# A change to a kernel

A Trainium2 kernel in raw Bass. Each change is traced through the code before it is run; then its result is given, and at the end why.

## The inputs

From the reference program:

~~~python
D_MODEL = 1024
BATCH = 1
SEQ = 128
DEPTH = 2
DEC_BATCH = 1
DEC_SEQ = 256
PAST_LEN = 128
GRID_W = 64
Q_BLOCK = 128
ROPE_BASE = 10000.0
EPS = 1e-6
N_EVEN = (DEPTH + 1) // 2
N_ODD = DEPTH // 2
CONV_CH = D_MODEL // 2
CONV_WIDTH = 31
CONV_PAD = CONV_WIDTH // 2
MLA_HEADS = 8
MLA_NOPE = 64
MLA_ROPE = 32
MLA_QK = MLA_NOPE + MLA_ROPE
MLA_V = 64
MLA_Q_RANK = 384
MLA_KV_RANK = 256
EVEN_IN = 2 * CONV_CH + MLA_Q_RANK + MLA_KV_RANK + MLA_ROPE
EVEN_OUT = CONV_CH + MLA_HEADS * MLA_V
DIFF_HEADS = 8
DIFF_DK = 64
DIFF_DV = 2 * DIFF_DK
DIFF_OUT = DIFF_HEADS * DIFF_DV
N_GROUPS = 4
EXPERTS_PER_GROUP = 8
N_EXPERTS = N_GROUPS * EXPERTS_PER_GROUP
TOP_K_IN_GROUP = 2
EXPERT_FF = 256
kernel_name = "hybrid_diffusion_conv_mla_diffattn_hmoe_step"
~~~

The reference program's inputs, by name, type and shape:

~~~text
x_prompt: float32 [1, 128, 1024]
x_sample: float32 [1, 256, 1024]
cache_mla_ckv: float32 [1, 1, 128, 256]
cache_mla_krope: float32 [1, 1, 128, 32]
cache_diff_k: float32 [1, 1, 128, 8, 2, 64]
cache_diff_v: float32 [1, 1, 128, 8, 128]
c: float32 [1, 1024]
c_ctx: float32 [1024]
ada_w: float32 [2, 1024, 6144]
ada_b: float32 [2, 6144]
norm1_g: float32 [2, 1024]
norm2_g: float32 [2, 1024]
ev_w_in: float32 [1, 1024, 1696]
ev_conv_w: float32 [1, 31, 512]
ev_conv_b: float32 [1, 512]
ev_conv_ln_g: float32 [1, 512]
ev_conv_ln_b: float32 [1, 512]
ev_q_norm_g: float32 [1, 384]
ev_w_qb: float32 [1, 384, 768]
ev_kv_norm_g: float32 [1, 256]
ev_w_kvb: float32 [1, 256, 1024]
ev_qn_g: float32 [1, 96]
ev_kn_g: float32 [1, 96]
ev_w_o: float32 [1, 1024, 1024]
od_w_qkv: float32 [1, 1024, 3072]
od_qn_g: float32 [1, 64]
od_kn_g: float32 [1, 64]
od_lambda_q1: float32 [1, 64]
od_lambda_k1: float32 [1, 64]
od_lambda_q2: float32 [1, 64]
od_lambda_k2: float32 [1, 64]
od_subln_g: float32 [1, 128]
od_w_o: float32 [1, 1024, 1024]
moe_wg: float32 [2, 1024, 4]
moe_bg: float32 [2, 4]
moe_we: float32 [2, 1024, 32]
moe_be: float32 [2, 32]
moe_w_gate: float32 [2, 32, 1024, 256]
moe_w_up: float32 [2, 32, 1024, 256]
moe_w_down: float32 [2, 32, 256, 1024]
~~~

## The kernel

This version passes the check below. Parts that the changes do not touch are left out, as marked.

~~~python
import math
from contextlib import ExitStack
import numpy as np
import concourse.bass as bass
from concourse import mybir
ALU = mybir.AluOpType
ACT = mybir.ActivationFunctionType
AX = mybir.AxisListType
F32 = mybir.dt.float32
U32 = mybir.dt.uint32
I32 = mybir.dt.int32
P = 128
# ... lines 13 to 16 left out
TOK = CTX + LAT
NT = TOK // P
EPS = 1e-6
CH, TAPS = 512, 31
NCH, PADC = CH // P, TAPS // 2
QR, KVR, ROPE, NOPE, HEADS = 384, 256, 32, 64, 8
QK = NOPE + ROPE
EVEN_IN = 2 * CH + QR + KVR + ROPE
REST = QR + KVR + ROPE
DK, DV = 64, 128
NG, EPG, NE, FF = 4, 8, 32, 256
ROWS = 64
ROUNDS = TOK // ROWS
PAIRS = 2 * TOK
# ... lines 31 to 36 left out
SLOT = 2048
CONVW = PADC + CTX + PADC + LAT + PADC
CONVO = CTX + PADC + LAT
# ... lines 40 to 60 left out
class PsumGroups:
    def __init__(self, start=0):
        self.names, self.at, self.reader, self.count = [], {}, [], []
        self.read = {"v": 0, "s": 0}
        self.filled_count, self.own_sem = [], {}
    def add(self, name, reader, own=None):
        self.at[name] = len(self.names)
        if own:
            self.own_sem[name] = own
        self.filled_count.append((self.filled_count[-1] if self.filled_count else 0) + (0 if own else 1))
        self.names.append(name)
        self.reader.append(reader)
        self.read[reader] += 1
        self.count.append(self.read[reader])
def attention_units(l):
# ... lines 76 to 82 stand in the diff
    n = len(attention_units(l))
    width, lag = ((1, 2), (2, 1))[l]
    for s in range(n // width + lag + 1):
        def units(behind):
            return [u for u in range(width * (s - behind), width * (s - behind) + width) if 0 <= u < n]
        yield (units(0), units(lag), units(lag + 1),
               ADA_AT_STEP.get(s) if l == 0 else None, ADA_AT_STEP.get(s - ADA_LAG) if l == 0 else None,
               [what for what, at in CONV_AT_STEP.items() if l == 0 and at == s])
def output_heads():
    steps = list(attention_steps(1))
    last_of = {(2 * NT * (h + 1) - 1): h for h in range(HEADS)}
    yield None
    for work in steps:
        yield next((last_of[u] for u in work[2] if u in last_of), None)
TURNED_READERS = ("sss", "ssv")
def psum_order():
# ... lines 99 to 104 left out
    for s in range(2):
        g.add(("ada", 0, s), "s")
        g.add(("adaT", 0, s), "v")
    for l in range(DEPTH):
        if l == 0:
            for i, (kind, js) in enumerate(IN_BLOCKS):
# ... lines 111 to 116 left out
                if i - 1 in ADA_AFTER_BLOCK:
                    g.add(("adaT",) + ADA_AFTER_BLOCK[i - 1], "v")
                if i in ADA_AFTER_BLOCK:
                    g.add(("ada",) + ADA_AFTER_BLOCK[i], "s")
# ... lines 121 to 140 left out
        for scores, turned, outs, sums, columns, conv in attention_steps(l):
# ... lines 142 to 147 left out
            if sums:
                g.add(("ada",) + sums, "s")
            if columns:
                g.add(("adaT",) + columns, "v")
            if "mean" in conv:
                g.add("conv_mean", "v")
            if "var" in conv:
                g.add("conv_var", "s")
        for j in range((NCH, KD)[l]):
            g.add(("oT", l, j), "s")
        g.add(("shift_row", l), "v")
        g.add(("shift_logits", l), "v")
        for c in range(KD):
            g.add(("out", l, c), "v")
            if c == 3:
                g.add(("sumsq", l, 1), "s", f"sumsq{l}_filled")
                g.add(("zc", l), "s", f"zc{l}_filled")
# ... lines 165 to 176 stand in the diff
            if i == 0:
                g.add(("first", l), "v")
    for b in range(2):
        for t in range(NT):
            g.add(("final", t, b), FINAL_READERS[b][t])
    return g
def weight_order():
    out = []
    def ada(l, s):
        for k in range(4):
            out.append((("ada", l, s, k), ("ada", l, s)))
    for l in range(DEPTH):
        if l == 0:
            ada(0, 0)
            for i, (kind, js) in enumerate(IN_BLOCKS):
# ... lines 192 to 195 left out
                if i in ADA_AFTER_BLOCK:
                    ada(*ADA_AFTER_BLOCK[i])
# ... lines 198 to 200 left out
            for s in sorted(ADA_AT_STEP):
                ada(*ADA_AT_STEP[s])
# ... lines 203 to 209 left out
def hybrid_trunk(nc, ins, tables, outs):
# ... lines 211 to 216 left out
    sorted_rows = nc.dram_tensor("sorted_rows", (PAIRS + ROWS, D), F32, kind="Internal").ap()
    with ExitStack() as ctx:
# ... lines 219 to 221 left out
        def sem(name):
            if name not in sems:
                sems[name] = ctx.enter_context(nc.semaphore(name))
            return sems[name]
# ... lines 226 to 231 left out
        a23 = sb("a23", [P, 8192])
# ... lines 233 to 236 left out
        a7 = sb("a7", [P, 1536 + NCH * CONVW])
# ... lines 238 to 275 left out
        beside_ring = [a23[:, SLOT * k:SLOT * k + SLOT] for k in range(4)]
# ... lines 277 to 281 left out
        glu_a = a6[:, 0:NCH * TOK].rearrange("p (c t) -> p c t", c=NCH)
        glu_g = a6[:, NCH * TOK:2 * NCH * TOK].rearrange("p (c t) -> p c t", c=NCH)
# ... lines 284 to 291 left out
        conv_acc = a3[:, 2048:2048 + NCH * CONVO].rearrange("p (c t) -> p c t", c=NCH)
# ... lines 293 to 295 left out
        uT = a7[:, NT * CH:NT * CH + NCH * CONVW].rearrange("p (c t) -> p c t", c=NCH)
# ... lines 297 to 305 left out
        sorted_in = [(a4, a5)[i // 3][:, i % 3 * D:(i % 3 + 1) * D] for i in range(PAIRS // P)]
        sortedT = a23[:, 0:KD * (PAIRS + ROWS)].rearrange("p (c r) -> p c r", c=KD)
# ... lines 308 to 318 left out
        conv_sq = a6[:, 0:NCH * CONVO].rearrange("p (c t) -> p c t", c=NCH)
# ... lines 320 to 323 left out
        for item in order:
            if item[0] == "experts":
                base_of[item[1]] = n
                n += 3 * NE
            else:
                piece_at[item[0]] = n
# ... lines 330 to 335 left out
        def slot_sem(i):
            return sem(f"slot{i % RING}_landed")
# ... lines 338 to 344 left out
        def is_filled(eng, name):
            if name in groups.own_sem:
                eng.wait_ge(sem(groups.own_sem[name]), 1)
            else:
                eng.wait_ge(sem("filled"), groups.filled_count[groups.at[name]])
# ... lines 350 to 373 left out
        def _(sp):
            def load_piece(i, src, width):
                sp.dma_start(slot(i)[:, 0:width].rearrange("p (k n) -> p k n", k=src.shape[1]), src).then_inc(slot_sem(i), 16)
            def free(i):
                if i >= RING and i - RING in last_reader:
                    is_filled(sp, last_reader[i - RING])
                elif i >= RING:
                    sp.wait_ge(sem("down_filled"), NE)
            def source(name):
                if name[0] == "ada":
                    _, l, s, k = name
                    return ada_w[l, 256 * k:256 * k + 256, D * s:D * s + D].rearrange("(k p) n -> p k n", p=P)
                if name[0] == "w_in":
                    b = name[1]
                    return w_in[0, :, 256 * b:min(256 * b + 256, EVEN_IN)].rearrange("(k p) n -> p k n", p=P)
                if name[0] == "w_qb":
                    return w_qb[0, :, 384 * name[1]:384 * name[1] + 384].rearrange("(k p) n -> p k n", p=P)
                if name[0] == "w_kvb":
                    return w_kvb[0].rearrange("(k p) n -> p k n", p=P)
                if name[0] == "w_qkv":
                    return w_qkv[0, :, 256 * name[1]:256 * name[1] + 256].rearrange("(k p) n -> p k n", p=P)
                w = (ev_wo, od_wo)[name[1]]
                return w[0, :, 256 * name[2]:256 * name[2] + 256].rearrange("(k p) n -> p k n", p=P)
            def expert_loads(l):
                def weights(n, t, steady, which=(0, 1, 2)):
                    for k in which:
                        w, used = ((e_gate, "gate_up_filled"), (e_up, "gate_up_filled"), (e_down, "down_filled"))[k]
                        i = expert_piece(l, n, k)
                        if steady:
                            sp.wait_ge(sem(used), BUFFERS * t + (NE * l + n - 1))
                        else:
                            free(i)
                        e = bass.ds(BUFFERS * t + n, 1)
# ... lines 407 to 412 stand in the diff
                weights(BUFFERS, 0, True, (0, 1))
                with sp.Fori(0, (NE - 2 * BUFFERS) // BUFFERS) as t:
                    for n in range(BUFFERS + 1, 2 * BUFFERS + 1):
                        weights(n, t, True, (0, 1))
                        weights(n - 1, t, True, (2,))
                weights(NE - 1, 0, True, (0, 1))
                weights(NE - 2, 0, True, (2,))
                weights(NE - 1, 0, True, (2,))
                def loads(j, e, i):
                    first = sp.value_load(starts[0:1, bass.ds(i + NE, 1)], min_val=0, max_val=PAIRS)
                    loaded = sem(f"further{l}_loaded")
                    if not (isinstance(i, int) and i == 0):
                        sp.wait_ge(sem(f"further{l}_added"), PAIR_ROUNDS * i)
                    sp.dma_start(te_further, sorted_rows[bass.ds(first, ROWS), :]).then_inc(loaded, 16)
                    for k, w in enumerate((e_gate, e_up, e_down)):
                        sp.dma_start(ring[:, k, :], w[l, bass.ds(e, 1)].rearrange("e (p k) n -> (e p) (k n)", p=P)).then_inc(loaded, 16)
                sp.wait_ge(sem("starts_ready"), l + 1)
                many = sp.value_load(overflow[0:1, l:l + 1], min_val=0, max_val=1)
                with sp.If(many > 0):
                    sp.wait_ge(sem("spread_added"), PAIR_ROUNDS * NE // 2 * (l + 1))
                    loads(0, 0, 0)
                    with sp.Fori(1, NE) as e:
                        loads(0, e, e)
                    with sp.Fori(1, ROUNDS - 1) as j:
# ... lines 437 to 442 stand in the diff
            sp.dma_start(packs[0:96, 0, :], ada_b.rearrange("l (n p) -> (l n) p", p=P)).then_inc(sem("vectors_loaded"), 16)
            sp.dma_start(packs[96:112, 0, :], n1g.rearrange("l (n p) -> (l n) p", p=P)).then_inc(sem("vectors_loaded"), 16)
            sp.dma_start(packs[112:128, 0, :], n2g.rearrange("l (n p) -> (l n) p", p=P)).then_inc(sem("vectors_loaded"), 16)
            at = 0
            for v in (ln_g[0], ln_b[0], qr_g[0], c_vec[0], c_ctx, sub_g[0]):
                k = v.shape[0] // P
                sp.dma_start(packs[at:at + k, 2, :], v.rearrange("(n p) -> n p", p=P)).then_inc(sem("vectors_loaded"), 16)
                at += k
            sp.dma_start(packs[0:124, 1, :], conv_w[0].rearrange("t (n p) -> (t n) p", p=P)).then_inc(sem("vectors_loaded"), 16)
# ... lines 452 to 461 stand in the diff
                    free(i)
                    if item[0] == ("w_in", 4):
                        is_filled(sp, ("xT", KD - 1))
                        sp.dma_start(ckv[:, 3, :], c_ckv[0, 0]).then_inc(sem("cache_loaded"), 16)
                        sp.dma_start(krope_c, c_krope[0, 0]).then_inc(sem("cache_loaded"), 16)
                    if item[0] == ("w_qkv", 4):
                        is_filled(sp, ("out", 0, 0))
                        sp.dma_start(k_o[:, 3, :], c_dk[0, 0].rearrange("p h m d -> p (h m d)")).then_inc(sem("cache_loaded"), 16)
                        sp.dma_start(v_o[:, 3, :], c_dv[0, 0].rearrange("p h d -> p (h d)")).then_inc(sem("cache_loaded"), 16)
                    load(item)
            for b in range(2):
                for t in range(NT):
                    is_read(sp, ("final", t, b))
                    dst = y_prompt[0] if t == 0 else y_sample[0, P * (t - 1):P * t, :]
                    sp.dma_start(dst[:, 512 * b:512 * b + 512], xout[:, t, 512 * b:512 * b + 512]).then_inc(sem("y_stored"), 16)
            sp.wait_ge(sem("y_stored"), 16 * 2 * NT)
        @block.tensor
        def _(pe):
# ... lines 480 to 485 left out
                    is_read(pe, groups.names[i - 8])
                return psum(name)
            def product(out, pairs, last=False, ready=None):
                for k, (lhsT, rhs) in enumerate(pairs):
                    if ready:
                        ready(k)
                    mm = pe.matmul(out, lhsT, rhs, start=(k == 0), stop=(k == len(pairs) - 1))
                if last:
                    mm.then_inc(sem("filled"), 1)
            def turn(out, parts):
                column = 0
                for part in parts:
                    r, w = part.shape[0], part.shape[1]
                    mm = pe.transpose(out[0:w, column:column + r], part, ident[0:r, 0:r])
# ... lines 500 to 507 stand in the diff
                return slot(i)
            def chunk_of_h(use):
                def ready(k):
                    pe.wait_ge(sem("h_lat_ready"), KD * use + k + 1)
                    pe.wait_ge(sem("h_ctx_ready"), KD * use + k + 1)
                return ready
            def ada_sums(l, s):
                out = opened(("ada", l, s))
                for k in range(0, KD, 2):
                    w = arrived("ada", l, s, k // 2).rearrange("p (k n) -> p k n", k=2)
                    for odd in range(2):
                        for half in range(2):
                            q = 32 * (2 * odd + half)
                            mm = pe.matmul(out[q:q + 32, :], condS[:, k + odd, :], w[:, odd, 512 * half:512 * half + 512],
                                           start=(k == 0), stop=(k == KD - 2), tile_position=(0, q))
                mm.then_inc(sem("filled"), 1)
            def ada_columns(l, s):
                out = opened(("adaT", l, s))
                is_read(pe, ("ada", l, s))
                for n in range(KD // 2):
                    mm = pe.transpose(out[:, P * n:P * n + P], ada_rows[:, P * n:P * n + P], ident[:, :])
                mm.then_inc(sem("filled"), 1)
# ... lines 530 to 548 left out
            def even_projections():
                for i, (kind, js) in enumerate(IN_BLOCKS):
# ... lines 551 to 562 left out
                    if i - 1 in ADA_AFTER_BLOCK:
                        ada_columns(*ADA_AFTER_BLOCK[i - 1])
                    if i in ADA_AFTER_BLOCK:
                        ada_sums(*ADA_AFTER_BLOCK[i])
# ... lines 567 to 591 left out
            def turned_heads(l):
                pe.wait_ge(sem("q_ready"), l + 1)
                for h in range(HEADS):
                    src = q_e[:, :, QK * h:QK * h + QK] if l == 0 else q_o[:, :, P * h:P * h + P]
                    turn(opened(("qT", l, h)), [src[:, t, :] for t in range(NT)])
# ... lines 597 to 600 left out
                for h in range(HEADS):
                    src = k_e[:, :, h, :] if l == 0 else k_o[:, :, P * h:P * h + P]
                    turn(opened(("kT", l, h)), [src[:, t, :] for t in range(4)])
            def attention(l):
# ... lines 605 to 607 left out
                for scores, turned, outs, sums, columns, conv in attention_steps(l):
# ... lines 609 to 628 left out
                    if sums:
                        ada_sums(*sums)
                    if columns:
                        ada_columns(*columns)
                    if "mean" in conv:
                        out = opened("conv_mean")
                        pe.wait_ge(sem("conv_ready"), 1)
                        product(out[:, 0:CONVO], [(ones[:, :], conv_acc[:, j, :]) for j in range(NCH)], True)
                    if "var" in conv:
                        out = opened("conv_var")
                        pe.wait_ge(sem("conv_squares"), NCH)
                        product(out[:, 0:CONVO], [(ones[:, :], conv_sq[:, j, :]) for j in range(NCH)], True)
            def mixer_out(l):
                order = [4, 5, 6, 7, 0, 1, 2, 3] if l == 0 else list(range(KD))
                def mixed(k):
                    c = order[k]
                    if l == 0 and c < NCH:
                        pe.wait_ge(sem("conv_out"), 2 * c + 2)
                    else:
                        is_read(pe, ("oT", l, c - NCH if l == 0 else c))
                if l == 0:
                    is_read(pe, ("o", l, NT * HEADS - 1))
                    for j in range(NCH):
                        turn(opened(("oT", l, j)), [o_e[:, t, P * j:P * j + P] for t in range(NT)])
                else:
                    for j in range(KD):
                        pe.wait_ge(sem("o_normed"), j + 1)
                        turn(opened(("oT", l, j)), [o_o[:, t, P * j:P * j + P] for t in range(NT)])
                out = opened(("shift_row", l))
                pe.wait_ge(sem("router_loaded"), 64)
                is_read(pe, ("adaT", l, 3))
# ... lines 660 to 679 left out
                    w = arrived("w_o", l, b).rearrange("p (k n) -> p k n", k=KD)
                    for c in range(2):
                        if b == 0 and c == 0:
                            first_out = opened(("shift_logits", l))
                            pe.wait_ge(sem("shift_row_ready"), l + 1)
                            product(first_out[:, 0:2 * (NG + NE)], [(ones[0:2, :], a4[0:2, 1516:1516 + 2 * (NG + NE)])], True)
                        product(opened(("out", l, 2 * b + c))[:, 0:TOK],
                                [(w[:, k, P * c:P * c + P], hT[:, k, :]) for k in order], True,
                                mixed if b == 0 and c == 0 else None)
                        if 2 * b + c in (3, 5, 7):
                            router_pair((2 * b + c - 3) // 2)
                router_pair(KD // 2 - 1)
            def routing(l):
                spread_rstd(l, 1)
# ... lines 694 to 699 stand in the diff
                        out = opened(("htok", l, t, b))
                        if t == 0:
                            ready(4 * b + 3)
                        turn(out, [hT[:, 4 * b + j, tile(t)] for j in range(4)])
                out = opened(("rank", l))
                pe.wait_ge(sem("chosen"), l + 1)
                m = rt[:, M_BOTH, :].rearrange("p (t e) -> p t e", t=NT)
# ... lines 707 to 715 stand in the diff
                        turn(opened(("sorted", l, i, b)), [sorted_in[i][:, c:D:KD] for c in range(4 * b, 4 * b + 4)])
                    if i == 0:
                        out = opened(("first", l))
                        for b in range(2):
                            is_read(pe, ("sorted", l, 0, b))
                        w = []
                        for k in range(2):
                            j = expert_piece(l, 0, k)
                            pe.wait_ge(slot_sem(j), landed(j))
                            w.append(slot(j).rearrange("p (k n) -> p k n", k=KD))
                        for c in range(KD):
                            for k in range(2):
                                mm = pe.matmul(out[ROWS * k:ROWS * k + ROWS, 0:FF], sortedT[:, c, 0:ROWS], w[k][:, c, :],
                                               start=(c == 0), stop=(c == KD - 1), tile_position=(0, ROWS * k))
# ... lines 730 to 845 left out
            for s in range(2):
                ada_sums(0, s)
                ada_columns(0, s)
# ... lines 849 to 861 left out
        def _(act):
# ... lines 863 to 876 left out
            def modulated(l, w):
# ... lines 878 to 884 left out
                    done(act.activation(std[:, 0:TOK], psum(("rstd", l, 1))[:, 0:TOK], ACT.Copy))
                if l == 0 and w == 0:
                    for s in range(2):
                        ada_copy(0, s)
                is_read(act, ("adaT", l, 3 * w + 1))
                act.wait_ge(sem("scales_ready"), 2 * l + w + 1)
                for c in range(KD):
                    if w == 0:
                        act.wait_ge(sem("hn_ready"), KD * l + c + 1)
                    else:
                        if c < HN_BY_VECTOR:
                            act.wait_ge(sem("hn_by_vector"), HN_BY_VECTOR * l + c + 1)
                        else:
                            act.wait_ge(sem("hn_by_pool"), (KD - HN_BY_VECTOR) * l + c - HN_BY_VECTOR + 1)
                        act.activation(hT[:, c, 0:CTX], hn[:, c, 0:CTX], ACT.Identity, scale=mcol(l, 3 * w + 1, c, 0),
# ... lines 900 to 905 stand in the diff
                    is_filled(act, ("adaT", l, s - 1) if s else ("adaT", 0, 5))
                done(act.activation(ada_rows[:, :], psum(("ada", l, s)), ACT.Copy))
            def head_std(l, i, buf, rows, width, view=None):
                act.activation(scratch[:, 0:rows * width], buf, ACT.Square).then_inc(sem("head_squares"), 1)
                act.wait_ge(sem("head_sums"), i + 1)
                act.activation(small[:, 2 * (i % 4) + 1, 0:rows], small[:, 2 * (i % 4), 0:rows], ACT.Sqrt,
                               scale=1.0 / width, bias=eps[:, 0:1]).then_inc(sem("head_stds"), 1)
            def output_squares(h):
                if h is not None:
                    is_read(act, ("o", 1, 2 * NT * (h + 1) - 1))
                    for t in range(NT):
                        k = NT * h + t
                        mark(act.activation(scratch[:, P * k:P * k + P], o_o[:, t, DV * h:DV * h + DV], ACT.Square, scale=DV ** -0.5,
                                            accum_out=small[:, 0, k:k + 1]))
            def experts(l):
# ... lines 921 to 943 left out
                act.wait_ge(sem("cache_stored"), 32 * (l + 1))
                for i in range(PAIRS // P):
# ... lines 946 to 948 left out
                    done(act.activation(sortedT[:, 4:8, P * i:P * i + P], psum(("sorted", l, i, 1)).rearrange("p (c r) -> p c r", c=4), ACT.Copy))
# ... lines 950 to 978 left out
            for l in range(DEPTH):
                squares(l, 0)
                modulated(l, 0)
                if l == 0:
                    act.wait_ge(sem("lambda_sums"), 1)
                    act.activation(lam[:, 2:4], lam[:, 0:2], ACT.Exp).then_inc(sem("lambda_exps"), 1)
                    for i, (kind, js) in enumerate(IN_BLOCKS):
                        if kind == "rest":
# ... lines 987 to 990 left out
                            if js:
                                if js == 1:
                                    act.wait_ge(sem("u_ready"), 2 * NCH)
# ... lines 994 to 1004 left out
                        if i in ADA_AFTER_BLOCK:
                            ada_copy(*ADA_AFTER_BLOCK[i])
# ... lines 1007 to 1019 left out
                    for t in range(NT + 1):
                        for b in range(2):
                            is_filled(act, ("kv", t, b))
                            src = psum(("kv", t, b)).rearrange("p (h e) -> p h e", h=4)
                            act.activation(k_e[:, t, 4 * b:4 * b + 4, 0:NOPE], src[:, :, 0:NOPE], ACT.Copy)
                            done(act.activation(v_e[:, t, 256 * b:256 * b + 256].rearrange("p (h e) -> p h e", h=4),
                                                src[:, :, NOPE:], ACT.Copy))
# ... lines 1027 to 1051 left out
                for scores, turned, outs, sums, columns, conv in attention_steps(l):
# ... lines 1053 to 1067 left out
                    if sums:
                        ada_copy(*sums)
                    if "squares" in conv:
                        is_read(act, "conv_mean")
                        for j in range(NCH):
# ... lines 1073 to 1083 left out
                for j in range((NCH, KD)[l]):
                    is_filled(act, ("oT", l, j))
                    dst, src = hT[:, (NCH, 0)[l] + j, :], psum(("oT", l, j))[:, 0:TOK]
                    done(act.activation(dst, src, ACT.Copy) if l == 0 else act.activation(dst, src, ACT.Identity, scale=col(C_SUB)))
                if l == 0:
                    for j in range(NCH):
                        act.wait_ge(sem("conv_normed"), j + 1)
                        for a, b, src in ((0, CTX, 0), (CTX, TOK, CTX + PADC)):
                            act.activation(hT[:, j, a:b], conv_acc[:, j, src:src + b - a], ACT.Silu, scale=col(C_LNG + j),
                                           bias=col(C_LNB + j)).then_inc(sem("conv_out"), 1)
                squares(l, 1)
                modulated(l, 1)
                for b in range(2):
                    for t in range(NT):
                        is_filled(act, ("htok", l, t, b))
                        done(act.activation(htok[:, t, 512 * b:512 * b + 512], psum(("htok", l, t, b)), ACT.Copy))
# ... lines 1100 to 1105 stand in the diff
                experts(l)
            act.wait_ge(sem("cache_stored"), 64)
            for b in range(2):
                for t in range(NT):
                    if FINAL_READERS[b][t] == "s":
                        is_filled(act, ("final", t, b))
                        done(act.activation(xout[:, t, 512 * b:512 * b + 512], psum(("final", t, b)), ACT.Copy))
        @block.vector
        def _(ve):
            step = [0]
            def mark(ins):
                step[0] += 1
                ins.then_inc(sem("vector_step"), 1)
                return step[0]
            def link(ins):
                ve.wait_ge(sem("vector_step"), mark(ins))
# ... lines 1122 to 1127 left out
            def ada_columns(l, s):
                is_filled(ve, ("adaT", l, s))
                b = cols[:, C_ADA + 48 * l + KD * s:C_ADA + 48 * l + KD * s + KD].rearrange("p (h n) -> p h n", h=2)
                into = mod[:, l, s, :, :].rearrange("p (h n) j -> p h n j", h=2)
                turned = psum(("adaT", l, s)).rearrange("p (n o h j) -> p o h n j", n=KD // 2, o=2, h=2)
                link(scaled(into, turned[:, 0, :, :, 0:2], over(b, 2), ALU.add))
                done(scaled(into, turned[:, 1, :, :, 0:2], into, ALU.add))
                if s % 3 == 1:
                    is_read(ve, ("adaT", l, s))
                    a = (C_N1 if s == 1 else C_N2) + KD * l
                    ve.scalar_tensor_tensor(out=mod[:, l, s, :, :], in0=mod[:, l, s, :, :], scalar=1.0,
                                            in1=over(cols[:, a:a + KD], 2), op0=ALU.add, op1=ALU.mult).then_inc(sem("scales_ready"), 1)
# ... lines 1140 to 1172 left out
            def conv_taps():
                for pair in ((0, 1), (2, 3)):
                    before = [0, 0]
                    for k in range(TAPS):
                        for i, j in enumerate(pair):
                            src = uT[:, j, k:k + CONVO]
                            w = col(C_CW + NCH * k + j)
                            if k == 0:
                                ins = ve.tensor_scalar(conv_acc[:, j, :], src, w, col(C_CB + j), ALU.mult, ALU.add)
                            else:
                                ve.wait_ge(sem("vector_step"), before[i])
                                ins = ve.scalar_tensor_tensor(out=conv_acc[:, j, :], in0=src, scalar=w, in1=conv_acc[:, j, :],
# ... lines 1185 to 1210 left out
            def attention(l, taps):
                units = attention_units(l)
                for scores, turned, outs, sums, columns, conv in attention_steps(l):
# ... lines 1214 to 1216 left out
                        ve.tensor_reduce(out=negmax[:, u:u + 1], in_=psum(("S", l, u))[:, 0:n], axis=AX.X, op=ALU.max,
                                         negate=True).then_inc(sem("negmax_ready"), 1)
# ... lines 1219 to 1242 left out
                    if columns:
                        ada_columns(*columns)
# ... lines 1245 to 1248 left out
                    if "centre" in conv:
                        is_filled(ve, "conv_mean")
                        for j in range(NCH):
# ... lines 1252 to 1254 left out
                    if "normed" in conv:
                        is_read(ve, "conv_var")
                        link(ve.reciprocal(rstd[:, :], std[:, :]))
                        for j in range(NCH):
# ... lines 1259 to 1268 left out
            def routing(l):
# ... lines 1270 to 1281 left out
                def top(out, src, op=ALU.max):
                    link(ve.tensor_reduce(out=out, in_=src, axis=AX.X, op=op))
                def first_of_equals(one, src, value, eq, rank, best, n):
                    link(scaled(eq, src, over(r(value), n), ALU.is_equal))
# ... lines 1286 to 1313 left out
                def both(i):
                    return rt[:, i:i + 2, :].rearrange("p k (t e) -> p k t e", t=NT)
                def of_the_choices(w, into):
                    link(scaled(both(M_WORK), both(M_ONE1), w.unsqueeze(1).to_broadcast((P, 2, NT, NE))))
                    top(rs[:, into:into + 2, :], both(M_WORK), ALU.add)
                of_the_choices(m(M_PLACE), R_P1)
                ins = ve.tensor_copy(idx_sorted[:, :], rs[:, R_P1:R_P2 + 1, :].rearrange("p k t -> p (k t)"))
                ins.then_inc(sem("places_ready"), 1)
                ve.wait_ge(sem("places_ready"), l + 1)
                if l:
                    ve.wait_ge(sem("rowsT_ready"), NE)
                first = rt[:, M_SEL:M_SEL2 + 1, :].rearrange("p a (j e) -> p (a j) e", e=NE)
                link(scaled(first, prefix[:, a, 16:].unsqueeze(1).to_broadcast((P, ROUNDS, NE)), over(turn_row[:, 0:ROUNDS], NE), ALU.add))
                link(ve.tensor_scalar(starts[:, :].rearrange("p (j e) -> p j e", e=NE), first, float(PAIRS), None, ALU.min))
                link(ve.tensor_reduce(out=rs[:, R_TURN, 0:1], in_=count, axis=AX.X, op=ALU.max))
# ... lines 1329 to 1334 stand in the diff
                ranks = rs[:, R_RANK1:R_RANK2 + 1, :].rearrange("p k t -> p (k t)")
                late = rt[:, M_WORK, 0:2 * NT * (ROUNDS - 1)].rearrange("p (i j) -> p i j", j=ROUNDS - 1)
                link(scaled(late, over(ranks, ROUNDS - 1), turn_row[:, 1:ROUNDS].unsqueeze(1).to_broadcast((P, 2 * NT, ROUNDS - 1)), ALU.is_ge))
                places = rs[:, R_P1:R_P2 + 1, :].rearrange("p k t -> p (k t)")
                top(places, late, ALU.add)
                link(scaled(ids, ids, ranks, ALU.add))
                link(ve.scalar_tensor_tensor(out=ids, in0=places, scalar=float(NE * ROWS - ROWS), in1=ids, op0=ALU.mult, op1=ALU.add))
                ve.wait_ge(sem("exp_given"), 2 * l + 2)
                top(r(R_GSUM), g(gexp), ALU.add)
                link(ve.tensor_scalar(r(R_D), r(R_ED), 1.0, None, ALU.add))
                link(scaled(r(R_GATE), r(R_GSUM), r(R_D)))
                link(ve.reciprocal(r(R_W1), r(R_GATE)))
                link(scaled(r(R_W2), r(R_W1), r(R_ED)))
# ... lines 1348 to 1353 stand in the diff
                    ve.wait_ge(sem("silu_done"), UNROLL * t + (base + n + 1))
                    up = psum(("first", l)) if n == 0 else bank[1]
                    scaled(hid[:, n % BUFFERS, :], sgate[:, n % BUFFERS, :], up[ROWS:2 * ROWS, 0:FF]).then_inc(sem("hid_ready"), 1)
                def place_weights(q, t=0):
                    count = UNROLL // 2 * t + (NE // 2 * l + q)
                    if NE // 2 * l + q:
                        ve.wait_ge(sem("weights_placed"), count)
                    place(weights_at[q % BUFFERS], pair_codes[:, bass.ds(UNROLL // 2 * t + q, 1)],
                          sem("choices_placed"), count + 1, sem("weights_placed"))
                def place(out, code, half_way, count, ready):
                    ve.scalar_tensor_tensor(out=chosen_by, in0=pair_rows[:, 0:2 * TOK], scalar=code, in1=pair_rows[:, 2 * TOK:4 * TOK],
                                            op0=ALU.is_equal, op1=ALU.mult).then_inc(half_way, 1)
                    ve.wait_ge(half_way, count)
                    scaled(out, chosen_by[:, 0:TOK], chosen_by[:, TOK:2 * TOK], ALU.add).then_inc(ready, 1)
                def add(q, rounds, t=0):
                    for r in rounds:
                        ve.wait_ge(sem("spread_filled"), PAIR_ROUNDS * (UNROLL // 2) * t + (PAIR_ROUNDS * (NE // 2 * l + q) + r + 1))
                        expert_residual(l, r, 4 + 2 * (r % 2)).then_inc(sem("spread_added"), 1)
# ... lines 1372 to 1377 left out
                ve.wait_ge(sem("cache_stored"), 32 * (l + 1))
                for i in range(PAIRS // P):
# ... lines 1380 to 1384 left out
                    done(ve.tensor_copy(sortedT[:, 0:4, P * i:P * i + P], psum(("sorted", l, i, 0)).rearrange("p (c r) -> p c r", c=4)))
# ... lines 1386 to 1433 left out
            for s in range(2):
                ada_columns(0, s)
            for l in range(DEPTH):
# ... lines 1437 to 1439 left out
                if l == 0:
# ... lines 1441 to 1453 left out
                    for i, (kind, js) in enumerate(IN_BLOCKS):
# ... lines 1455 to 1461 left out
                        if i - 1 in ADA_AFTER_BLOCK:
                            ada_columns(*ADA_AFTER_BLOCK[i - 1])
# ... lines 1464 to 1479 left out
                    for t in range(4):
                        src = proj[:, t, QR + KVR:REST] if t < NT else krope_c
                        ve.tensor_copy(k_e[:, t, :, NOPE:], src.unsqueeze(1).to_broadcast((P, HEADS, ROPE))).then_inc(sem("k_rope_placed"), 1)
# ... lines 1483 to 1506 left out
                    ve.wait_ge(sem("cache_stored"), 32)
# ... lines 1508 to 1530 left out
            ve.wait_ge(sem("cache_stored"), 64)
# ... lines 1532 to 1537 left out
        def _(pool):
            step = [0]
            def link(ins):
                step[0] += 1
                ins.then_inc(sem("pool_step"), 1)
                pool.wait_ge(sem("pool_step"), step[0])
# ... lines 1544 to 1569 left out
            pool.dma_start(sorted_rows[PAIRS:PAIRS + ROWS, :], a7[0:ROWS, 0:D]).then_inc(sem("pad_stored"), 16)
# ... lines 1571 to 1581 left out
            def modulated(l, w):
                is_read(pool, ("adaT", l, 3 * w + 1))
# ... lines 1584 to 1588 left out
            for l in range(DEPTH):
# ... lines 1590 to 1594 left out
                    pool.dma_start(new_ckv[0, 0], ckv[:, 0, :]).then_inc(sem("cache_stored"), 16)
                    pool.dma_start(new_krope[0, 0], proj[:, 0, QR + KVR:REST]).then_inc(sem("cache_stored"), 16)
# ... lines 1597 to 1605 left out
                    for i, (buf, ready) in enumerate(((q_o, "q_ready"), (k_o, "k_ready"))):
                        pool.wait_ge(sem("heads_normed"), i + 2)
                        if i == 1:
                            pool.dma_start(new_dk[0, 0].rearrange("p h m d -> p (h m d)"), k_o[:, 0, :]).then_inc(sem("cache_stored"), 16)
                        half = DK // 2
                        for t in (1, 2):
                            x = buf[:, t, :].rearrange("p (r e) -> p r e", e=DK)
                            cos, sin = (rope32[:, t - 1, k, :].unsqueeze(1).to_broadcast((P, 2 * HEADS, half)) for k in range(2))
                            tmp = [rope_tmp[:, k, :].rearrange("p (r e) -> p r e", e=half) for k in range(3)]
                            rope(x[:, :, 0:half], x[:, :, half:], cos, sin, tmp, ready if t == 2 else None, 2)
                    for b in (10, 11):
                        is_read(pool, ("qkv", b, 0))
                    pool.dma_start(new_dv[0, 0].rearrange("p h d -> p (h d)"), v_o[:, 0, :]).then_inc(sem("cache_stored"), 16)
                is_read(pool, ("rstd", l, 1))
                for c in range(HN_BY_VECTOR, KD):
                    pool.tensor_tensor(out=hn[:, c, :], in0=xT[:, c, :], in1=std[:, 0:TOK], op=ALU.mult).then_inc(sem("hn_by_pool"), 1)
                is_read(pool, ("htok", l, NT - 1, 1))
                pool.wait_ge(sem("cache_stored"), 32 * (l + 1))
                link(pool.memset(sortedT[:, :, PAIRS:], 0.0))
                pool.wait_ge(sem("places_ready"), l + 1)
                for k in range(2):
                    for t in range(NT):
                        pool.indirect_dma_start(out=sorted_rows, out_offset=bass.IndirectOffsetOnAxis(ap=idx_sorted[:, NT * k + t:NT * k + t + 1], axis=0),
                                                in_=htok[:, t, :], in_offset=None).then_inc(sem("rows_sorted"), 16)
                pool.wait_ge(sem("starts_ready"), l + 1)
                is_read(pool, ("sorted", l, PAIRS // P - 1, 0))
                is_read(pool, ("sorted", l, PAIRS // P - 1, 1))
                def rows_copy(n, t=0):
                    if NE * l + n >= BUFFERS:
                        pool.wait_ge(sem("gate_up_filled"), BUFFERS * t + (NE * l + n - 1))
                    first = pool.value_load(starts[0:1, bass.ds(BUFFERS * t + n, 1)], min_val=0, max_val=PAIRS)
                    pool.tensor_copy(teT[n % BUFFERS], sortedT[:, :, bass.ds(first, ROWS)]).then_inc(sem("rowsT_ready"), 1)
                pool.nop().then_inc(sem("rowsT_ready"), 1)
                rows_copy(1)
                with pool.Fori(0, NE // BUFFERS - 1) as t:
                    for n in range(BUFFERS, 2 * BUFFERS):
                        rows_copy(n, t)
            pool.wait_ge(sem("cache_stored"), 64)
def rope_tables(rot):
    quarter = rot // 4
    freqs = np.power(np.float32(10000.0), -np.arange(quarter, dtype=np.float32) / np.float32(quarter)).astype(np.float32)
    row = np.repeat(np.arange(LAT // 64, dtype=np.float32), 64)
# ... lines 1648 to 1670 left out
~~~

## The check

Each version is built for the chip and then run in the instruction-level simulator with its race detector on. The run must end, and the outputs must be finite and agree with the reference within bounds. A version can fail by a data race, a semaphore race, a deadlock, NaN or inf, wrong values, a read of memory that it has not written, or a refusal by the build. The simulator fills memory that was never written with NaN and refuses most reads of bytes that still belong to an earlier tile.

## Change 1, to the kernel above

~~~diff
--- before.py
+++ after.py
@@ -76,7 +76,8 @@
     return [(h, t, m) for h in range(HEADS) for t in range(NT) for m in range((1, 2)[l])]
 IN_BLOCKS = [("glu_a", (0, 1)), ("glu_g", (0, 1)), ("glu_a", (2, 3)), ("glu_g", (2, 3)), ("rest", 0), ("rest", 1), ("rest", 2)]
 ADA_AFTER_BLOCK = {1: (0, 2), 2: (0, 3), 3: (0, 4), 4: (0, 5), 5: (1, 0)}
-ADA_AT_STEP = {2 + 5 * i: (1, 1 + i) for i in range(5)}
+ADA_AT_STEP = {3: (1, 1), 10: (1, 2), 17: (1, 3)}
+ADA_BESIDE = [(0, 1), (1, 4), (1, 5)]
 ADA_LAG = 3
 CONV_AT_STEP = {"mean": 8, "centre": 8, "squares": 9, "var": 11, "std": 11, "normed": 12}
 def attention_steps(l):
@@ -165,12 +166,19 @@
                 g.add(("zl", l), "s", f"zl{l}_filled")
         g.add(("rstd", l, 1), "s")
         g.add(("router", l), "v")
+        if l == 0:
+            g.add(("ada",) + ADA_BESIDE[1], "s")
         for b in range(2):
             for t in range(NT):
                 g.add(("htok", l, t, b), "s")
         g.add(("rank", l), "v")
+        if l == 0:
+            g.add(("adaT",) + ADA_BESIDE[1], "v")
+            g.add(("ada",) + ADA_BESIDE[2], "s")
         for i in range(NT):
             g.add(("codes", l, i), "s")
+        if l == 0:
+            g.add(("adaT",) + ADA_BESIDE[2], "v")
         for i in range(PAIRS // P):
             for b in range(2):
                 g.add(("sorted", l, i, b), "vs"[b])
@@ -407,6 +415,9 @@
                         sp.dma_start(slot(i), w[l, e].rearrange("e (p k) n -> (e p) (k n)", p=P)).then_inc(slot_sem(i), 16)
                 for n in range(BUFFERS):
                     weights(n, 0, False)
+                if l == 0:
+                    is_filled(sp, ("ada",) + ADA_BESIDE[1])
+                    load_beside(*ADA_BESIDE[2])
                 sp.wait_ge(sem("rows_sorted"), 16 * 2 * NT * (l + 1))
                 for i, rows in enumerate(sorted_in):
                     sp.dma_start(rows, sorted_rows[P * i:P * i + P, :]).then_inc(sem(f"sorted{i}_loaded"), 16)
@@ -437,6 +448,10 @@
                         with sp.Fori(0, NE) as e:
                             loads(j, e, NE * j + e)
                     sp.wait_ge(sem(f"further{l}_added"), PAIR_ROUNDS * (ROUNDS - 1) * NE)
+            def load_beside(l, s):
+                for k in range(4):
+                    src = source(("ada", l, s, k))
+                    sp.dma_start(beside_ring[k].rearrange("p (k n) -> p k n", k=2), src).then_inc(sem(f"beside{k}_landed"), 16)
             def load(item):
                 src = source(item[0])
                 load_piece(piece_at[item[0]], src, src.shape[1] * src.shape[2])
@@ -452,10 +467,12 @@
             sp.dma_start(packs[124:128, 1, :], conv_b[0].rearrange("(n p) -> n p", p=P)).then_inc(sem("vectors_loaded"), 16)
             for i, item in enumerate(order):
                 if i == 4:
-                    for k in range(4):
-                        src = source(("ada", 0, 1, k))
-                        sp.dma_start(beside_ring[k].rearrange("p (k n) -> p k n", k=2), src).then_inc(sem(f"beside{k}_landed"), 16)
+                    load_beside(0, 1)
                 if item[0] == "experts":
+                    if item[1] == 0:
+                        is_filled(sp, ("oT", 0, NCH - 1))
+                        sp.wait_ge(sem("conv_out"), 2 * NCH)
+                        load_beside(*ADA_BESIDE[1])
                     expert_loads(item[1])
                 else:
                     i = piece_at[item[0]]
@@ -500,8 +517,8 @@
                     column += r
                 mm.then_inc(sem("filled"), 1)
             def arrived(*name):
-                if name[:3] == ("ada", 0, 1):
-                    pe.wait_ge(sem(f"beside{name[3]}_landed"), 16)
+                if name[0] == "ada" and name[1:3] in ADA_BESIDE:
+                    pe.wait_ge(sem(f"beside{name[3]}_landed"), 16 * ADA_BESIDE.index(name[1:3]) + 16)
                     return beside_ring[name[3]]
                 i = piece_at[name]
                 pe.wait_ge(slot_sem(i), landed(i))
@@ -694,6 +711,8 @@
                 out = opened(("router", l))
                 pe.wait_ge(sem("logits_scaled"), l + 1)
                 turn(out, [zs[:, tile(t)] for t in range(NT)])
+                if l == 0:
+                    ada_sums(*ADA_BESIDE[1])
                 ready = chunk_of_h(2 * l + 1)
                 for b in range(2):
                     for t in range(NT):
@@ -707,9 +726,14 @@
                 for t in range(NT):
                     product(out[:, NE * t:NE * t + NE], [(ones[:, :], m[:, s, :]) for s in range(t)] + [(below[:, :], m[:, t, :])])
                 product(out[:, NE * NT:NE * NT + NE], [(ones[:, :], m[:, s, :]) for s in range(NT)], True)
+                if l == 0:
+                    ada_columns(*ADA_BESIDE[1])
+                    ada_sums(*ADA_BESIDE[2])
                 pe.wait_ge(sem("diagonals_ready"), l + 1)
                 for i in range(NT):
                     product(opened(("codes", l, i)), [(ones[:, :], diagonals[:, 4 * i:4 * i + 4, :])], True)
+                if l == 0:
+                    ada_columns(*ADA_BESIDE[2])
                 for i in range(PAIRS // P):
                     pe.wait_ge(sem(f"sorted{i}_loaded"), 16 * (l + 1))
                     for b in range(2):
@@ -900,6 +924,8 @@
                                        bias=mcol(l, 3 * w, c, 0)).then_inc(sem("h_ctx_ready"), 1)
                     act.activation(hT[:, c, CTX:], hn[:, c, CTX:], ACT.Identity, scale=mcol(l, 3 * w + 1, c, 1),
                                    bias=mcol(l, 3 * w, c, 1)).then_inc(sem("h_lat_ready"), 1)
+                    if (l, w, c) == (0, 1, 3):
+                        ada_copy(*ADA_BESIDE[1])
             def ada_copy(l, s):
                 is_filled(act, ("ada", l, s))
                 if (l, s) != (0, 0):
@@ -1100,6 +1126,8 @@
                 for i, (src, dst, n) in enumerate(((gsub, gexp, NT * NG), (rs[:, R_D, :], rs[:, R_ED, :], NT))):
                     act.wait_ge(sem("exp_asked"), 2 * l + i + 1)
                     act.activation(dst, src, ACT.Exp).then_inc(sem("exp_given"), 1)
+                if l == 0:
+                    ada_copy(*ADA_BESIDE[2])
                 for i in range(NT):
                     is_filled(act, ("codes", l, i))
                     done(act.activation(pair_rows[:, 512 * i:512 * i + 512], psum(("codes", l, i)), ACT.Copy))
@@ -1329,6 +1357,8 @@
                 link(ve.tensor_scalar(overflow[:, l:l + 1], rs[:, R_TURN, 0:1], float(ROWS), None, ALU.is_gt))
                 ve.nop().then_inc(sem("starts_ready"), 1)
                 done(ve.nop())
+                if l == 0:
+                    ada_columns(*ADA_BESIDE[1])
                 of_the_choices(m(M_RANK), R_RANK1)
                 of_the_choices(turn_row[:, :].unsqueeze(1).to_broadcast((P, NT, NE)), R_ID1)
                 ids = rs[:, R_ID1:R_ID2 + 1, :].rearrange("p k t -> p (k t)")
@@ -1348,6 +1378,8 @@
                 scaled(diagonals, ident[:, :].unsqueeze(1).to_broadcast((P, 4 * NT, P)),
                        over(rs[:, R_ID1:R_ID1 + 4, :].rearrange("p k t -> p (k t)"), P)).then_inc(sem("diagonals_ready"), 1)
                 ve.tensor_scalar(pair_codes, turn_row[:, 0:NE:2], row_of[:, 0:1], None, ALU.add).then_inc(sem("pair_codes_ready"), 1)
+                if l == 0:
+                    ada_columns(*ADA_BESIDE[2])
             def experts(l):
                 base = NE * l
                 def hidden(n, t=0):
~~~

### Trace

**Step 1. The diff, hunk by hunk.**
- `ADA_AT_STEP` keeps three groups, (1,1), (1,2), (1,3), at steps 3, 10 and 17. `ADA_BESIDE` lists (0,1), (1,4), (1,5).
- `psum_order` adds `ada`(1,4) after `router`, `adaT`(1,4) and `ada`(1,5) after `rank`, and `adaT`(1,5) after `codes`, for l = 0.
- `expert_loads` adds a wait for `ada`(1,4) filled, then a load of (1,5) into `beside_ring`.
- `load_beside` is a new helper: four DMAs, semaphores `beside{k}_landed`.
- The main SP loop calls it for (0,1), and for (1,4) before the layer 0 experts after two waits.
- `arrived` waits for 16, 32 or 48 on `beside{k}_landed`.
- PE gains two `ada_sums` and two `ada_columns` in routing.
- ACT gains `ada_copy`(1,4) after chunk 3 of `modulated(0, 1)` and `ada_copy`(1,5) before the `codes` copies.
- Vector gains `ada_columns`(1,4) after the `rank` read and (1,5) at the end of `routing`.

**Step 2. Attention steps.** Layer 0 has 8 × 3 = 24 units, width 1 and lag 2, so steps run 0 to 26. Sums fall at 3, 10, 17 and columns at 6, 13, 20. `ada_copy`(1,1) waits for `adaT`(1,0), which block 6 fills through `ADA_AFTER_BLOCK[5]`. The middle copy (1,2) at step 10 waits for `adaT`(1,1) from step 6, and (1,3) at 17 waits for the one from 13. Each earlier transpose has finished reading `ada_rows` before the next overwrite. `psum_order` and the engines take these steps from the same generator, which closes the order.

**Step 3. PSUM order of the new groups.** PE issues router, ada(1,4), htok ×6, rank, adaT(1,4), ada(1,5), codes ×3, adaT(1,5), sorted. The group list has the same sequence. On ACT the "s" readers run rstd, ada(1,4), htok, ada(1,5), codes. On Vector they run router, rank, adaT(1,4), adaT(1,5). Both match the code: `done(ve.nop())` for rank stands just before `ada_columns(*ADA_BESIDE[1])`.

**Step 4. Can the new waits form a cycle?** ACT stops after chunk 3 for ada(1,4). PE fills that group before it asks for any chunk of `hT`, since `ada_sums` stands above `ready = chunk_of_h(...)`. PE needs `beside{k}_landed` ≥ 32. SP issues that load after `is_filled(("oT", 0, NCH - 1))` and `conv_out` ≥ 8, both produced earlier in the mixer. ACT's four `conv_out` pairs precede `squares(l, 1)`, so ACT does not need the router for them. For (1,5), SP waits only for ada(1,4), already supplied, and PE waits for 48. ACT copies (1,5) after the second exp. Vector's `ada_columns`(1,4) needs PE past rank and ACT's copy of (1,4), neither of which waits on the second exp. No cycle appears among the printed lines. The `free(i)` waits in `weights(n, 0, False)` point at earlier readers; `last_reader` is left out.

**Step 5. Counts.** `beside{k}_landed` gets 16 per load, one load per k per round. Round two is issued only after oT(0,3), by which time PE has passed its ≥ 16 wait. Round three is issued only after ada(1,4) is filled, so PE has consumed ≥ 32. Two DMAs in flight never share one semaphore. `scales_ready` rises for (0,1), (0,4), (1,1), (1,4), giving 4 for layer 1, w = 1, as `2 * l + w + 1` asks.

**Step 6. Ring shift.** Eight fewer pieces pass through the ring. Positions come from `piece_at`, `base_of` and `slot(i)`, so they move together. The value of `RING` is left out.

**Step 7. What else lives in the beside bytes?** `beside_ring = [a23[:, SLOT * k:SLOT * k + SLOT] for k in range(4)]` with SLOT = 2048 covers columns 0 to 8191 of `a23`. `sortedT = a23[:, 0:KD * (PAIRS + ROWS)]`. NT is 3 (128 context plus 256 latent tokens), PAIRS is 768, KD is 8, so it spans 8 × 832 = 6656 columns, 0 to 6655. All four beside pieces overlap it: k = 3 begins at 6144.

**Step 8. The (1,4) tenancy.** Does anything write `sortedT` before PE has read (1,4)? The Pool memset waits for `is_read(pool, ("htok", l, NT - 1, 1))`. PE issues `ada_sums`(1,4) before htok, and the Trainium skill's TensorE page says matmuls complete in program order, so a filled and read htok(0,2,1) implies those reads are over. This load also follows `conv_out` ≥ 8, which covers the readers of `conv_acc`. Other tenants of `a23` at that time stand in left-out lines.

**Step 9. The (1,5) tenancy, copies.** Vector and ACT copy `sortedT[:, 0:4, ...]` and `[:, 4:8, ...]` only after the `sorted` groups are filled. PE issues those behind `ada_sums`(1,5). The copies are therefore ordered after the weights' last read.

**Step 10. The (1,5) tenancy, memset.** A third writer of `sortedT` exists on Pool:
`is_read(pool, ("htok", l, NT - 1, 1))`, `pool.wait_ge(sem("cache_stored"), 32 * (l + 1))`, `link(pool.memset(sortedT[:, :, PAIRS:], 0.0))`.
The three lines are printed consecutively and no hunk touches them. With l = 0 the memset writes columns 832c + 768 to 832c + 831 for c = 0 to 7: first trip 768–831 in piece 0, middle trip c = 4 at 4096–4159 in piece 2, last trip c = 7 at 6592–6655 in piece 3.

Does either wait cover the (1,5) data? The htok wait covers PE work up to the last htok. `ada_sums(*ADA_BESIDE[2])` comes later, after the rank products, which wait for `chosen`. `cache_stored` ≥ 32 comes from Pool's own two DMAs, `new_ckv` and `new_krope`, and says nothing about SP's loads or PE's reads. Neither wait involves `beside{k}_landed` or ada(1,5).

**Step 11. Timing of both sides.** SP issues (1,5) once ada(1,4) is filled and the first expert buffers are issued. That can fall before or after the last htok read. If the DMA lands first, Pool can zero 64 columns in each of eight strips before PE reads them. If the DMA lands later, it overwrites the zeroed pad of `sortedT`. PE's reads of `beside_ring` are likewise unordered with the memset. The SBUF page of the Trainium skill puts DMA and engine accesses on separate ports, so nothing in the memory path supplies an order either. In the old code no weights were in `a23` at this point, as (0,1) had been consumed at the start.

**Step 12. Remaining places.** The later `indirect_dma_start` calls write DRAM rows from `htok`, away from `a23`. `ada_rows` is written by the two late ACT copies; its address and possible tenants in routing are left out. The new matmuls use the same operand shapes and `tile_position` as the existing ones, so legality is unchanged.

**Step 13. Weighing.** Deadlock and semaphore counts close on printed lines. The unordered overlap between Pool's memset of `sortedT[:, :, PAIRS:]` and both the (1,5) DMA and its PE reads exists on every schedule, since no chain of waits links them. Corrupted layer 1 modulation values or a dirty pad could follow, but the race detector should object at the overlapping accesses first. The forecast is a data race in `a23`.

Verdict before the run: it fails with a data race (chance of passing: 5 in 100).

### Result

The version failed with a data race.

~~~text
RaceCondition: Single-core race (core 0)
WRITE(a23) without proper synchronization with prior op READ(a23) which is PE instruction #845, but this WRITE is only synchronized with PE instructions through #830.
Prior Instruction I-1832 :  PE Matmult out=[dt.float32@banks_set+131584:[[4096, 32], [1, 512]]] in=[dt.float32@a23_set+512:[[8192, 128], [1, 512]], dt.float32@condS_set:[[256, 128], [1, 32]]] start_tensor_calc=True stop_tensor_calc=False tile_size=(128, 32) tile_position=(0, 32) 
Current Instruction I-7976 :  PL Memset wait:S[cache_stored]>=32 out=[dt.float32@a23_set+768:[[8192, 128], [832, 8], [1, 64]]] mode=Const constant=0  update:S[pool_step]++1
~~~

## Trying a fix

Step 10 found this fault. The Pool memset of `sortedT` at `a23` column 768 is ordered only through PE #830, the last htok transpose; nine rank matmuls and four transposes later, #845 reads columns 512 to 1023 for (1,5). The memset needs a wait for `ada`(1,5) filled.

~~~diff
--- before.py
+++ after.py
@@ -1654,4 +1654,6 @@
                 is_read(pool, ("htok", l, NT - 1, 1))
                 pool.wait_ge(sem("cache_stored"), 32 * (l + 1))
+                if l == 0:
+                    is_filled(pool, ("ada",) + ADA_BESIDE[2])
                 link(pool.memset(sortedT[:, :, PAIRS:], 0.0))
                 pool.wait_ge(sem("places_ready"), l + 1)
~~~

PE fills `ada`(1,5) only after `beside{k}_landed` reaches 48, so one wait orders both the DMA writes and the weight reads before the memset. Nothing printed on the way to that group, neither the rank products nor ACT's copy of (1,4) nor SP's load, waits for this memset or the later scatter, so no cycle appears. The remaining risk is an unprinted tenant of `a23` or `ada_rows` that the first race hid. Chance of passing: 83 in 100.

The patched version passed the check.

The patched version passed, which confirms that `ada`(1,5) filled was the missing order; it was not run on a chip. This cures the fault: one wait puts the memset behind PE's last read of those weights and behind the loads PE waited for. It gives up an overlap: Pool's scatters into `sorted_rows`, which need none of these weights, now stand behind it too. No other printed place needs mending.

## Why change 1 failed

The deciding rule is from the Trainium skill's architecture page: engines run in parallel and are ordered only by semaphores. Before the change the same memset was safe, because the only beside weights, (0,1), were consumed long before the last htok. A chip could therefore be harmed, with zeroed weights or a pad overwritten by the DMA (not run).

The trace in hindsight. The forecast was right. Step 10 decided it: it tested each wait before the memset against the (1,5) load and reads, and its strips recount correctly.

Step 7 took 3 tiles and 768 pairs although the lines defining `CTX` and `LAT` are left out; the message's `[832, 8]` agrees with 768 + 64. Step 8 leaned on left-out aliasing when it tied `conv_acc`, a view of `a3`, to `a23`. Step 12 placed the scatters away from `a23` although the line that places `htok` is left out. Step 4 never walked the `is_read(pe, groups.names[i - 8])` waits. The patched version keeps those groups and the (1,4) load, so the simulator accepted both. The race of the DMA with the memset, from step 11, was not the pair reported; the added wait orders it too.

To carry over. When a load is moved into a buffer that other views share, list every reader and writer of those views on every engine, small pad memsets included. Check that each write that overlaps the loaded bytes is ordered either before the new load or after the load's last reader, and that each read of what those bytes held earlier is ordered before the new load.
